# A change to a kernel

A Trainium2 kernel in raw Bass. Each change is traced through the code before it is run; then its result is given, and at the end why.

## The inputs

From the reference program:

~~~python
D_MODEL = 2048
BATCH = 1
SEQ = 256
DEPTH = 1
N_MIXERS = 2
N_HEADS = 16
HEAD_DIM = 128
N_KV_GROUPS = 4
HEADS_PER_GROUP = N_HEADS // N_KV_GROUPS
CMP_BLOCK = 32
CMP_STRIDE = 16
CMP_HIDDEN = 2 * HEAD_DIM
SEL_BLOCK = 64
SEL_TOPK = 16
WINDOW = 512
Q_BLOCK = 128
N_GATES = 3
KV_WIDTH = N_KV_GROUPS * HEAD_DIM
NSA_IN_COLS = N_HEADS * HEAD_DIM + 6 * KV_WIDTH + N_GATES * N_HEADS
REL_BUCKETS = 32
REL_MAX_DIST = 128
SSM_GROUP = 16
SSM_GROUPS = D_MODEL // SSM_GROUP
SSM_STATE = 64
D_FF = ((8 * D_MODEL + 2) // 3 + 255) // 256 * 256
N_NSA_LAYERS = (DEPTH + N_MIXERS - 1) // N_MIXERS
N_S5_LAYERS = DEPTH // N_MIXERS
RMS_EPS = 1e-6
NEG_INF = -1e30
FORCE_SCORE = 1e9
MIX_WIDTH = D_MODEL
BLOCK = 128
EPS = 1e-6
SWA_HEADS = 16
SWA_KV_HEADS = 2
SWA_HEAD_DIM = 64
SWA_GROUP = SWA_HEADS // SWA_KV_HEADS
WINDOW_2 = 128
MLA_HEADS = 8
MLA_Q_RANK = 384
MLA_KV_RANK = 128
MLA_NOPE_DIM = 128
MLA_ROPE_DIM = 64
MLA_V_DIM = 128
MLA_QK_DIM = MLA_NOPE_DIM + MLA_ROPE_DIM
def setup_inputs(seed=0):
    out = dict(first_inputs(seed))
    for name, value in second_inputs(seed + 1).items():
        if name != "x":
            out[name + "_2"] = value
    return out
def setup_inputs(seed=0):
    import zlib
    import numpy as np
    out = dict(_drawn_inputs(seed))
    spreads = {}
    factors = {'mix_norm_g': 7.388,
     'ffn_norm_g': 4.024,
     'final_norm_g': 2.806,
     'cmp_pos_k': 8.0,
     'b_mod_2': 3.729,
     'attn_norm_g_2': 8.0,
     'swa_sinks_2': 45.867,
     'rel_bias_2': 3.033,
     'mla_q_norm_g_2': 8.0,
     'mla_kv_norm_g_2': 8.0,
     'mlp_norm_g_2': 6.159,
     'final_norm_g_2': 7.775}
    for name, (base, spread) in spreads.items():
        noise = np.random.default_rng([zlib.crc32(name.encode()), seed]).standard_normal(out[name].shape)
        drawn = base * np.exp(spread * noise) if base else spread * noise
        out[name] = __import__('jax').numpy.asarray(drawn.astype(out[name].dtype))
    for name, factor in factors.items():
        out[name] = (out[name] * factor).astype(out[name].dtype)
    return out
~~~

## The kernel

This version passes the check below. Parts that the changes do not touch are left out, as marked.

~~~python
import math
from collections import deque
import numpy as np
import concourse.bass as bass
from concourse import mybir
F32 = mybir.dt.float32
F32R = mybir.dt.float32r
ALU = mybir.AluOpType
ACT = mybir.ActivationFunctionType
AX_X = mybir.AxisListType.X
S = 256
D = 2048
KT = D // 128
FF1 = 5632
FF2 = 8192
NEG = -1e30
EPS = 1e-6
NRAW = 4
KB = 1024
BASE = 16 * KB + 128
IN_NAMES = [
    "x", "rel_bias", "mix_norm_g", "ffn_norm_g", "final_norm_g", "nsa_w_in", "nsa_w_out",
# ... lines 23 to 32 left out
    def onehot(dist, far):
        t = np.zeros((33, len(dist)), np.float32)
        for i, d in enumerate(dist):
            if 0 <= d < far:
                t[bucket[d], i] = 1.0
            else:
                t[32, i] = 1.0
        return t
# ... lines 41 to 54 left out
WIDE = [("w", 0, 0, 0, 2 * S), ("w", 128, 1, 0, 2 * S)]
TOK512 = [("t0", 0, 0, 0, 512), ("t1", 0, 1, 0, 512)]
CMP = [("c", 0, 0, 0, 256)]
class Plan:
    def __init__(self):
        self.slabs, self.chunks, self.parts, self.order = [], [], [], []
        self.loads = []
        self.bank_turn = {}
        self.bank_count = {b: 0 for b in range(4, 8)}
    def slab(self, kind, arg, w, row0, kts, c0, ncol, groups, x, per=None, base=0, cols=None):
        per = per or max(1, min(8, 2048 // ncol))
        s = dict(tail={("down1z", 12): 1, ("out2", 12): 1, ("down2z", 12): 2}.get((kind, arg), 0), i=len(self.slabs), kind=kind, arg=arg, w=w, row0=row0, kts=kts, c0=c0, nc=ncol,
                 groups=groups, x=x, base=base, cols=cols or slice(c0, c0 + ncol), reg=len(self.slabs) % 2)
        s["list"] = [(s, k, min(per, kts - k), k + per >= kts) for k in range(0, kts, per)]
        self.slabs.append(s)
        return s
    def queue(self, *together):
        for i in range(max(len(s["list"]) for s in together)):
            for s in together:
                if i < len(s["list"]):
                    n = len(self.chunks)
                    _, _, nk, last = s["list"][i]
                    self.chunks.append(s["list"][i])
                    h = nk if nk == 4 and s["groups"] is WIDE else (nk + 1) // 2
                    for a, z in ((0, h), (h, nk)):
                        if z > a:
                            self.parts.append((n, a, z))
                    s["end"] = len(self.parts)
    def chain(self, chunks):
        for c in chunks:
            n = len(self.chunks)
            self.chunks.append(c)
            h = c[2] // 2
            self.parts += [(n, 0, h), (n, h, c[2])] if c[2] != 4 or c[1] == 0 else [(n, 0, 4)]
    def mix(self, some, others):
        first, *rest = [c for s in some for c in s["list"]]
        later = [c for s in others for c in s["list"]]
        self.chain([first] + [c for pair in zip(rest, later) for c in pair] + later[len(rest):])
    def uses(self, unit, *banks):
        for b in banks:
            self.bank_turn[unit, b] = self.bank_count[b]
            self.bank_count[b] += 1
    def put(self, *unit):
        self.order.append(unit)
XTILES = [(0, 2), (2, 4), (4, 8), (8, 12), (12, 16)]
XLOAD = {0: [0], 1: [1], 3: [2], 4: [3, 4]}
BANKS_OF = {"toep": (5, 7), "gates": (5,), "kcc": (4,), "vcc": (5,), "cscore": (6,), "cturn": (6,), "cmpturn": (4,),
            "scores": (4, 5), "turn": (6,), "values": (7,), "vrows": (5,), "xturn": (4, 5), "rowcast": (6,)}
def make_plan():
    P = Plan()
    slab, queue, put = P.slab, P.queue, P.put
    w = "nsa_w_in"
    nsa = {kind: [slab(kind, i, w, 0, KT, c + 256 * i, 256, WIDE, "h1") for i in range(2)]
           for kind, c in (("kc", 2048), ("vc", 2560), ("ks", 3072), ("kw", 4096))}
    nsa["vs"] = slab("vs", 0, w, 0, KT, 3584, 512, TOK512, "h1")
    nsa["gl"] = slab("gl", 0, w, 0, KT, 5120, 48, [("s", 0, 0, 0, 2 * S)], "h1")
    nsa["vw"] = slab("vw", 0, w, 0, KT, 4608, 512, TOK512, "h1")
    nsa["q"] = [slab("q", i, w, 0, KT, 256 * i, 256, WIDE, "h1") for i in range(8)]
    cmps = [dict(i=f"cmp{kv}", kind="cmp", arg=kv, w=("cmp_w1_k", "cmp_w1_v")[kv], row0=0, kts=32, c0=0, nc=256,
                 groups=CMP, x="z", tail=0, cols=slice(0, 256)) for kv in range(2)]
    for s in cmps:
        s["list"] = [(s, k, 8, k == 24) for k in range(0, 32, 8)]
    first, second = nsa["kc"]
# ... lines 118 to 129 left out
    def down(kind, w, row0, kts, x, pair=False):
        new = [slab(kind, 4 * i, w, row0, kts, 512 * i, 512, TOK512, x) for i in range(4)]
        if pair:
            queue(new[0], new[1])
        else:
            queue(new[0])
            queue(new[1])
        queue(new[2])
        queue(new[3])
        return new
# ... lines 140 to 157 left out
    W = "w_in_2"
# ... lines 159 to 168 left out
    def uq_columns(j):
        nope = [192 * h + c for h in (2 * j, 2 * j + 1) for c in range(128)]
        rope = [192 * h + 128 + c for h in (2 * j, 2 * j + 1) for c in range(64)]
        return nope + rope + [c ^ 32 for c in rope]
# ... lines 173 to 198 left out
    for n, (s, k, nk, _) in enumerate(P.chunks):
# ... lines 200 to 219 left out
    side, later, every = deque(), [], []
    st = dict(split=0, cursor=0, rate=1, due=0.0, parts=0, held=[], owed=0, gemv=0.0, credit=0.0)
# ... lines 222 to 241 left out
    def load(what, i):
        P.loads.append((what, i))
        put("load", len(P.loads) - 1)
        return len(P.loads) - 1
    def split():
        if st["split"] < len(P.parts):
            u = st["split"]
            n, a, _ = P.parts[u]
            if a == 0:
                load("w", n)
            put("split", u)
            st["split"] += 1
    def step():
        u = side.popleft()
        if u is None:
            return
        if callable(u):
            u()
        else:
            unit(*u)
    def flush_later():
        todo = later[:]
        later.clear()
        for u in todo:
            unit(*u)
    def tick():
        st["due"] += st["rate"]
        while st["due"] >= 1:
            st["due"] -= 1
            if side:
                step()
    def drain():
        while side:
            step()
    def next_gemv():
        if not gemvs:
            return
        p, j = gemvs.popleft()
        load("g", (p, j))
        put("gemv", p, j)
        if j == 15 and p in (1, 4):
            put("factors", p // 4)
        if j == 15 and p in (2, 5):
            put("gate", p)
    def ahead(s, k):
        if s["arg"] >= 2:
            return KT
        step = k // 4 * 2 + s["arg"]
        if step < 2:
            return (4 + k, 8 + k // 2)[step]
        return 11 + (step - 2) * 2 + (k % 4 >= 2)
# ... lines 293 to 306 left out
        elif x in ("h2", "h3", "h5"):
            while have[x] <= k:
                step()
    def row_half(s, h):
        put("half", s["i"], h)
        if s["kind"] == "down1z":
            put("gainhalf", s["arg"], h)
        else:
            put("sqhalf", 2 if s["kind"] == "out2" else 3, s["arg"], h)
    def idle(n):
        put("ones", n, P.bank_count[7])
    def finish_by_halves(s):
        which = {"down1z": "h4", "out2": "h6", "down2z": None}[s["kind"]]
# ... lines 320 to 341 left out
    def finish_slab(s):
# ... lines 343 to 351 left out
        if kind in ("kc", "vc", "ks", "kw", "q"):
            if have["rstd"]:
                put("feat", s["i"])
            else:
                unscaled.append(s["i"])
        if kind == "gl":
            side.extend([None, ("gates",)])
        elif kind == "ka":
            side.extend([None] * 3 + [("vrows",)])
        elif kind == "out1":
            put("sumsq", 0, m0)
            side.extend([None] * 3 + [("xturn", "h3", m0)])
            if m0 == 12:
# ... lines 365 to 433 left out
    def run(*ss):
        for _ in range(sum(len(s["list"]) for s in ss)):
            run_chunk()
# ... lines 437 to 451 left out
    every.extend(lambda i=i: put("table_in", i, st["cursor"]) for i in range(4))
# ... lines 453 to 455 left out
    drain()
    st["gemv"] = 0.0
    run(*nsa["ks"], *nsa["kw"], *cmps)
    st["gemv"] = 0.4
    run(nsa["vs"], nsa["gl"], nsa["vw"])
    side.extend([("kcc",), ("vcc",)])
    run(*nsa["q"][0:2])
    drain()
    got = {"h2": [], "h5": []}
    P.split_no, P.put_no = {}, {}
    hl_end = {"h2": nsa_end, "h5": in2_end}
    def hl_free(x, k):
        return hl_end[x] - (3 - k // 4 if x == "h2" else 0)
    P.hl_free = hl_free
    def flush(x):
        while got[x] and st["parts"] >= hl_free(x, got[x][0]):
            ks = [got[x].pop(0)]
            while got[x] and len(ks) < 4 and got[x][0] // 4 == ks[0] // 4:
                ks.append(got[x].pop(0))
            for k in ks:
                P.split_no[x, k] = st["splits"] + 1
            st["splits"] += 1
            if x == "h2":
                P.h2_splits = st["splits"]
            put("hsplit", x, ks[0], len(ks))
            have[x] = ks[-1] + 1
    st["splits"] = st["puts"] = 0
    flushing.append("h2")
    def branches(i):
        return 1 if i >= 24 else 2
    def attention(at, lo, n, last, x):
        for i in range(lo, n + 3 if last else n):
            if i >= 1:
                def s0(i=i):
                    if i - 1 < n and at + i > 1:
                        put("soft3", at + i - 1)
                    if i >= 2 and i - 2 < n:
                        unit("turn", at + i - 2, 0)
                side.append(s0)
            def s1(i=i):
                if i < n:
                    unit("scores", at + i)
                    put("soft1", at + i)
            side.append(s1)
            def s2(i=i):
                if 0 <= i - 2 < n and branches(at + i - 2) == 2:
                    unit("turn", at + i - 2, 1)
                if i < n:
                    put("soft2", at + i)
                    if at + i == 0:
                        put("soft3", 0)
            side.append(s2)
            if i >= 3:
                def s3(i=i):
                    unit("values", at + i - 3)
                    put("out", at + i - 3)
                    k = i - 3
                    if at + k == 31:
                        put("warm", 1)
                    if st["parts"] >= hl_free(x, k) and (x == "h2" or k >= 8):
                        flush(x)
                        st["puts"] += 1
                        P.put_no[at + k] = st["puts"]
                        have[x] = k + 1
                    else:
                        got[x].append(k)
                side.append(s3)
    st["rate"], st["gemv"] = 1.3, 0.0
    for g in range(4):
        side.extend([None, None, ("cscore", g), None, None, None, ("cturn", g)])
        attention(0, 4 * g, 4 * g + 4, g == 3, "h2")
        if g < 3:
            run(*nsa["q"][2 * g + 2:2 * g + 4])
    st["rate"] = 1.6
    run(out1[0], out1[1])
    st["credit"] = 0.0
# ... lines 532 to 568 left out
    def __init__(self, e):
        self.e, self.seen = e, {}
    def wait_ge(self, sem, v):
        if v > self.seen.get(sem.num, 0):
            self.seen[sem.num] = v
            self.e.wait_ge(sem, v)
def build(nc, A, out):
    P = make_plan()
    ORDER, SLABS, CHUNKS, PARTS = P.order, P.slabs, P.chunks, P.parts
# ... lines 578 to 584 left out
    def sem(name):
        return nc.alloc_semaphore(name)
    def sb(name, shape, dt=F32, offset=None):
        size = int(np.prod(shape[1:])) * 4
        if offset is None:
            offset = at[0]
            at[0] += (size + 31) // 32 * 32
        return nc.alloc_sbuf_tensor_at("m_" + name, shape, dt, offset=offset)
# ... lines 593 to 598 left out
    gates = sb("gates", [128, 3, 16, 4])
# ... lines 600 to 610 left out
    SK = sb("SK", [128, 8, 4])
# ... lines 612 to 627 left out
    X = sb("X", [128, 2, D], offset=big_at)
    HL = sb("HL", [128, KT, 2, S], F32R)
    HI, LO = HL[:, :, 0, :], HL[:, :, 1, :]
    RAW = [sb(f"RAW{i}", [128, 2048]) for i in range(NRAW)]
    WHI = [sb(f"WHI{i}", [128, 1024], F32R) for i in range(4)]
    WLO = [sb(f"WLO{i}", [128, 1024], F32R) for i in range(4)]
    acc_at = at[0]
    CROW = sb("CROW", [128, D])
    U = at[0]
    assert U + 76 * KB <= 229344, (U, 229344 - U)
    def un(name, shape, kb, dt=F32):
        return sb(name, shape, dt, offset=U + int(kb * KB))
    OH = un("OH", [33, 768], 16)
# ... lines 641 to 650 left out
    kcT = un("kcT", [128, 4, S], 60)
    vcT = un("vcT", [128, 4, S], 64)
    hidV = un("hidV", [128, 2, 4, 32], 66)
    gsum = un("gsum", [128, 2, 48], 67)
    Z = un("Z", [128, 32, 60], 68)
    ZR = [un(f"ZR{i}", [128, 256], 60 + 4 * i) for i in range(2)]
    ZHL = [un(f"ZHL{i}", [128, 32, 2, 60], 32 * i, F32R) for i in range(2)]
# ... lines 658 to 660 left out
    HIDH = un("HIDH", [128, 24, S], 0, F32R)
    HIDL = un("HIDL", [128, 24, S], 24, F32R)
    H3 = un("H3", [128, KT, 2, S], 0, F32R)
    H3H, H3L = H3[:, :, 0, :], H3[:, :, 1, :]
    HXH = un("HXH", [128, 8, S], 32, F32R)
    HXL = un("HXL", [128, 8, S], 40, F32R)
    SA = [un(f"SA{i}", [128, 4, S], 48 + 4 * i) for i in range(2)]
    HT = [un(f"HT{i}", [128, 4, S], 56 + 4 * i) for i in range(2)]
    JUNKX = un("JUNKX", [128, D], 48)
    GROW = un("GROW", [128, D], 64)
    JUNK = un("JUNK", [128, 512], 72)
    GATED = un("GATED", [128, 2, 512], 72)
    XG = un("XG", [128, 2, D], 0)
    XGT = un("XGT", [128, KT, S], 16)
    qaT = un("qaT", [128, 8, S], 0)
    Kpad = un("Kpad", [128, 2, 2, S], 8)
    Vpad2 = un("Vpad2", [128, 2, 2, 2, 128], 12)
    CQH = un("CQH", [128, 4, S], 16, F32R)
    CQL = un("CQL", [128, 4, S], 20, F32R)
# ... lines 680 to 687 left out
    CSQ = un("CSQ", [128, 4, S], 52)
# ... lines 689 to 693 left out
    YROW = un("YROW", [128, 2, D], 48)
# ... lines 695 to 697 left out
    region = [nc.alloc_psum_tensor(f"region{i}", [128, 2, 512], F32) for i in range(2)]
    bank = {i: nc.alloc_psum_tensor(f"bank{i}", [128, 512], F32) for i in range(4, 8)}
    ss = bank[6][:, 0:S]
    gate_rows = [nc.dram_tensor(n, [D], F32, kind="Internal").ap() for n in ("gate_out2", "gate_down2")]
    toep = [nc.dram_tensor(n, [16, 384], F32, kind="Internal").ap() for n in ("toepA", "toepB")]
    cols, bmod, posT = consts[:, 0:100], consts[:, 100:196], consts[:, 196:260]
# ... lines 704 to 706 left out
    l_ident, l_gain, l_consts, l_tabs, l_w2 = [sem(n) for n in ("l_ident", "l_gain", "l_consts", "l_tabs", "l_w2")]
# ... lines 708 to 716 left out
    p_kcc, p_vcc, p_cscore, p_cturn, p_scores, p_turn, p_values, p_vrows, p_latent, p_xturn, p_row = [sem(n) for n in (
        "p_kcc", "p_vcc", "p_cscore", "p_cturn", "p_scores", "p_turn", "p_values", "p_vrows", "p_latent", "p_xturn", "p_row")]
    b_out = {b: sem(f"b_out{b}") for b in range(4, 8)}
# ... lines 720 to 725 left out
        "v_set", "v_h1", "v_feat", "v_scaled", "v_lo", "v_x", "v_mod", "v_rstd", "v_vzero", "v_pc0", "v_cmp", "v_cp")]
    v_nm, v_sk, v_step, v_p, v_hsplit, v_h3, v_hid, v_hidlo, v_ht, v_norm, v_gained, v_stat, v_spread = [sem(n) for n in (
        "v_nm", "v_sk", "v_step", "v_p", "v_hsplit", "v_h3", "v_hid", "v_hidlo", "v_ht", "v_norm", "v_gained", "v_stat", "v_spread")]
    v_gates, v_sinks, v_latlo, v_rope, v_gmul, v_yg, v_store = [sem(n) for n in (
        "v_gates", "v_sinks", "v_latlo", "v_rope", "v_gmul", "v_yg", "v_store")]
    a_zhi, a_cright, a_gelu, v_zlo = [sem(n) for n in ("a_zhi", "a_cright", "a_gelu", "v_zlo")]
    o_z = sem("o_z")
    a_rowsq = sem("a_rowsq")
    a_gl, a_gates, v_gsum, v_hidv = [sem(n) for n in ("a_gl", "a_gates", "v_gsum", "v_hidv")]
    o_zero = sem("o_zero")
    free_sem = {0: r_out[0], 1: r_out[1], "x": v_x}
    def halves(s):
        return [region[s["reg"]][:, b, :] for b in range(2)]
    def left(s):
        return region[s["reg"]][:, :, 0:S]
    def right(s):
        return region[s["reg"]][:, :, S:2 * S]
    def stacked(u, n):
        return WHI[u % 4][:, 0:96 * n].rearrange("p (k a n) -> p k a n", k=n, a=2)
    def by_token(t, n):
        a = t[:, :]
        return bass.AP(tensor=a.tensor, offset=a.offset, ap=[list(a.ap[0]), [0, n], [1, S]])
    def spread(a, n):
        return bass.AP(tensor=a.tensor, offset=a.offset, ap=[list(d) for d in a.ap] + [[0, n]])
    def from_right(a, first, n, jump=1):
        return bass.AP(tensor=a.tensor, offset=a.offset + first, ap=[list(d) for d in a.ap[:-1]] + [[-jump, n]])
    def block_sums(half):
        return bank[4][:, 256:496].rearrange("p (m h c) -> p m h c", m=2, h=2)[:, :, half, :]
    def two(b):
        return b[:, :].rearrange("p (m s) -> p m s", m=2)
    def name_slab(kind, arg=0):
        return next(s for s in SLABS if s["kind"] == kind and s["arg"] == arg)
    def freed(kind, arg=0):
        s = name_slab(kind, arg)
        return free_sem[s["free"][0]], s["free"][1]
    def ready(kind, arg=0):
        s = name_slab(kind, arg)
        return v_feat, s["feat"]
    def turn_no(unit, b):
        return P.bank_turn[unit, b]
    def filled(unit, b):
        return P.bank_turn[unit, b] + 1
    def head_tile(i):
        return ("h2", i) if i < 16 else ("h5", i - 16)
    def turned(i, br):
        return 2 * i + br + 1 if i < 24 else 48 + i - 24 + 1
    def tensor_program(e):
        w = Waits(e)
        w.wait_ge(v_set, 1)
        for _ in range(10):
            e.matmul(bank[7][:, 0:128], ones[:, :], ones[:, :], start=True, stop=True)
        def bank_empty(unit, b):
            w.wait_ge(b_out[b], turn_no(unit, b))
        def tile_of(s, kx):
            x = s["x"]
            if x == "z":
                xh, xl = ZHL[s["arg"]][:, kx, 0, :], ZHL[s["arg"]][:, kx, 1, :]
            elif x == "h1":
                n = next(i for i, (a, z) in enumerate(XTILES) if a <= kx < z)
                w.wait_ge(a_h1, n + 1)
                w.wait_ge(v_h1, n + 1)
                xh, xl = HI[:, kx, :], LO[:, kx, :]
            elif x in ("h2", "h5"):
                if (x, kx) in P.split_no:
                    w.wait_ge(a_hsplit, P.split_no[x, kx])
                    w.wait_ge(v_hsplit, P.split_no[x, kx])
                else:
                    w.wait_ge(b_out[7], filled(("values", kx + (16 if x == "h5" else 0)), 7))
                xh, xl = HI[:, kx, :], LO[:, kx, :]
            elif x == "h3":
                w.wait_ge(b_out[4 + kx % 4 // 2], filled(("xturn", "h3", kx // 4 * 4), 4 + kx % 4 // 2))
                xh, xl = H3H[:, kx, :], H3L[:, kx, :]
            elif x in ("h4", "h6"):
                w.wait_ge(a_norm, kx + (1 if x == "h4" else 17))
                w.wait_ge(v_norm, kx + (1 if x == "h4" else 17))
                xh, xl = HI[:, kx, :], LO[:, kx, :]
            elif x in ("hid1", "hid2"):
                w.wait_ge(a_hid, s["hid0"] + kx // 2 + 1)
                w.wait_ge(v_hidlo, s["hid0"] + kx // 2 + 1)
                if x == "hid2":
                    xh, xl = HIDH[:, kx, :], HIDL[:, kx, :]
                elif kx < 16:
                    xh, xl = HI[:, kx, :], LO[:, kx, :]
                else:
                    xh, xl = HXH[:, kx - 16, :], HXL[:, kx - 16, :]
            else:
                m = kx if x == "cq" else 3
                if x == "cq":
                    w.wait_ge(*freed("cq"))
                else:
                    w.wait_ge(v_latlo, 1)
                xh, xl = CQH[:, m, :], CQL[:, m, :]
            return xh, xl
# ... lines 819 to 836 left out
        def weights(n, kk, half=0):
# ... lines 838 to 888 left out
            if by_halves and half == 0:
                if fin:
                    mm.then_inc(p_first, 1)
            elif kk == z - 1:
                mm.then_inc(p_part, 1)
        def scores(i):
            w.wait_ge(b_out[4], turn_no(("scores", i), 4))
            w.wait_ge(b_out[5], turn_no(("scores", i), 5))
            if i < 16:
                g = i // 4
                w.wait_ge(*ready("ks", g // 2))
                w.wait_ge(*ready("kw", g // 2))
                w.wait_ge(*ready("q", i // 2))
                pairs = [lambda blk, n, kT=kT: [(qT[:, i, 128 * blk:128 * blk + 128], kT[:, g, 0:n])] for kT in (ksT, kwT)]
            elif i < 24:
                h = i - 16
                w.wait_ge(*freed("qa", h // 2))
                w.wait_ge(*freed("ka"))
                w.wait_ge(o_zero, 2)
                pairs = [lambda blk, n, par=par: [(qaT[:, h, 128 * blk:128 * blk + 128], Kpad[:, h // 4, par, 0:n])] for par in range(2)]
            else:
                h = i - 24
                w.wait_ge(v_rope, 2 + h // 2)
                w.wait_ge(*freed("ukv", h // 2))
                pairs = [lambda blk, n: [(qnT[:, h, 128 * blk:128 * blk + 128], knT[:, h, 0:n]),
                                         (qrT[:, h // 2, 128 * blk:128 * blk + 128], KRpad[:, h % 2, 0:n])]]
            for br, pair in enumerate(pairs):
                for blk, bk, o, n in ((0, bank[4], 128 * br, 128), (1, bank[5], 256 * br, 256)):
                    pr = pair(blk, n)
                    for j, (lhs, rhs) in enumerate(pr):
                        mm = e.matmul(bk[:, o:o + n], lhs, rhs, start=j == 0, stop=j == len(pr) - 1, skip_group_check=True)
            mm.then_inc(p_scores, 1)
        def turn(i, br):
            q = (i if i < 16 else i - 16) % 3
            sp = SP1[q] if i < 16 else SP2[q]
            w.wait_ge(v_p, i + 1)
            w.wait_ge(b_out[6], turn_no(("turn", i, br), 6))
            for dst, src in ((0, 512 + 128 * br), (128, 256 * br), (256, 256 * br + 128)):
                tp = e.transpose(bank[6][:, dst:dst + 128], sp[:, src:src + 128], ident[:, :])
            tp.then_inc(p_turn, 1)
        def values(i):
# ... lines 930 to 934 left out
            if i < 16:
                g = i // 4
                w.wait_ge(*freed("vs"))
                w.wait_ge(*freed("vw"))
                w.wait_ge(b_out[5], filled(("vcc",), 5))
                w.wait_ge(b_out[6], filled(("turn", i, 1), 6))
                mm.append((o[:, 0:S], Vpad[:, i, :], PcT[:, g, :]))
                v = [lambda k, t=t: t[:, k, 128 * g:128 * g + 128] for t in (vs, vw)]
            elif i < 24:
                w.wait_ge(b_out[5], filled(("vrows",), 5))
                w.wait_ge(b_out[6], filled(("turn", i, 1), 6))
                v = [lambda k, par=par: Vpad2[:, (i - 16) // 4, par, k, :] for par in range(2)]
            else:
                w.wait_ge(b_out[6], filled(("turn", i, 0), 6))
                v = [lambda k: vb[:, k, 128 * (i - 24):128 * (i - 24) + 128]]
            for br, vv in enumerate(v):
                mm.append((o[:, 0:S], vv(0), pt[:, br, 0:256]))
                mm.append((o[:, 128:S], vv(1), pt[:, br, 256:384]))
            for j, (dst, lhs, rhs) in enumerate(mm):
                ins = e.matmul(dst, lhs, rhs, start=j == 0, stop=j == len(mm) - 1, skip_group_check=True)
            ins.then_inc(p_values, 1)
        def rows_turned(which, m0, halves=(0, 1)):
            src = XG if which == "h4" else X
# ... lines 958 to 1061 left out
    def quarter(which, m0, h):
        if which == "h4":
            return v_gained, m0 // 2 + h + 1
        return v_x, name_slab("out1" if which == "h3" else "out2", m0)["x0"] + h + 1
    def product_no(x, m):
        return (m + 1 if m < 2 else m // 2 + 2) + (9 if x == "h6" else 0)
    def turned_no(which, m0):
        return {"h3": 0, "h4": 4, "h6": 8}[which] + m0 // 4 + 1
    def hid_buffers_free(w, s):
        h = s["hid"]
        if h < 12:
            w.wait_ge(p_part, P.out1_end)
        elif h < 22:
            w.wait_ge(p_part, P.down1_end[0])
        elif h < 34:
            w.wait_ge(p_part, P.out2_end)
        else:
            w.wait_ge(p_part, P.down2_end[0 if h < 44 else 1])
    def hid_tiles(s):
        k = 2 * s["arg"]
        if s["kind"] == "relu":
            return HIDH[:, k:k + 2, :], HIDL[:, k:k + 2, :]
        return (HI[:, k:k + 2, :], LO[:, k:k + 2, :]) if k < 16 else (HXH[:, k - 16:k - 14, :], HXL[:, k - 16:k - 14, :])
    def quarter_of(pair, h):
        return pair[h % 4 // 2][:, 2 * (h % 2):2 * (h % 2) + 2, :]
    def feat_tiles(s):
        k = 2 * s["arg"]
        return {"kc": kcT, "vc": vcT, "ks": ksT, "kw": kwT, "q": qT, "qa": qaT}[s["kind"]][:, k:k + 2, :]
    def softmax_parts(i):
        return [(br if blk else 2 + br, 256 * br if blk else 512 + 128 * br, 128 * (blk + 1), br, blk)
                for br in range(1 if i >= 24 else 2) for blk in (1, 0)]
    def unit_buffers(i):
        local = i if i < 16 else i - 16
        return local, (SP1 if i < 16 else SP2)[local % 3], stat[:, local % 3, :, :]
    def raw_of(what, index):
        n = load_no[what, index]
        return RAW[n % NRAW], l_raw[n % NRAW], 16 * (n // NRAW + 1)
    load_no = {x: n for n, x in enumerate(P.loads)}
    def sum_read(r):
        return b_out[6], filled(("sum", r), 6)
    out_rows = out[0].rearrange("(t p) d -> p t d", p=128)
    def scalar_program(e):
# ... lines 1104 to 1108 left out
        def root(dst, src, n):
            return e.activation(dst, src, ACT.Sqrt, bias=epsc[:, 0:1], scale=1.0 / n)
# ... lines 1111 to 1176 left out
        for u in ORDER:
# ... lines 1178 to 1224 left out
            elif name == "gates":
                w.wait_ge(b_out[5], filled(("gates",), 5))
                w.wait_ge(v_rstd, 1)
                for b in range(2):
# ... lines 1229 to 1236 left out
                for kv in range(2):
                    for par in range(2):
                        ins = e.activation(Vpad2[:, kv, par, :, 64 * par:64 * par + 64], src[:, :, 64 * kv:64 * kv + 64], ACT.Copy)
                ins.then_inc(b_out[5], 1)
            elif name == "zsplit":
                kv, = arg
                w.wait_ge(o_z, kv + 1)
                e.activation(ZHL[kv][:, :, 0, :], Z[:, :, :], ACT.Copy).then_inc(a_zhi, 1)
            elif name == "cmpend":
                kv, = arg
                w.wait_ge(p_part, slab_end[f"cmp{kv}"])
                e.activation(ZR[kv][0:120, :], bank[4][0:120, 0:256], ACT.Copy).then_inc(b_out[4], 1)
            elif name == "cmpturn":
# ... lines 1250 to 1252 left out
            elif name == "gelu":
                kv, = arg
                w.wait_ge(b_out[4], filled(("cmpturn", kv), 4))
                src = dst = hidT[:, kv, :, :]
                if kv == 1:
                    w.wait_ge(v_hidv, 1)
                    src, dst = src.rearrange("p k (g c) -> p k g c", g=4), hidV[:, :, :, 0:15]
                e.activation(dst, src, ACT.Gelu_apprx_tanh).then_inc(a_gelu, 1)
            elif name == "kcc":
                w.wait_ge(p_kcc, 1)
# ... lines 1263 to 1392 left out
            elif name == "store":
# ... lines 1394 to 1398 left out
                w.wait_ge(v_store, 3 * h + 2)
                e.dma_start(out_rows[:, h, 512:1024], YROW[:, h, 512:1024]).then_inc(l_out, 16)
    def vector_program(e):
        w = Waits(e)
        e.memset(ones[:, :], 1.0).then_inc(v_set, 1)
        e.memset(eps2c[:, :], EPS * EPS).then_inc(v_set, 1)
        e.memset(epsc[:, :], EPS).then_inc(v_set, 1)
        e.memset(eps192c[:, :], 192 * EPS)
        e.memset(rela[32:33, :], NEG).then_inc(v_set, 1)
        e.memset(relb[32:33, :], NEG).then_inc(v_set, 1)
        n_step, n_gated = [0], [0]
        def step(ins):
            ins.then_inc(v_step, 1)
            n_step[0] += 1
        def stepped():
            w.wait_ge(v_step, n_step[0])
        def add_rows(s, hs):
            kind, reg = s["kind"], halves(s)
            c = slice(128 * s["arg"], 128 * s["arg"] + 512)
            if kind in ("out1", "down1", "down1z"):
# ... lines 1419 to 1421 left out
                for h in hs:
                    e.tensor_tensor(X[:, h, c], reg[h][:, :], X[:, h, c], ALU.add).then_inc(v_x, 1)
            else:
                if kind == "out2":
# ... lines 1426 to 1516 left out
        for u in ORDER:
# ... lines 1518 to 1527 left out
            elif name == "split":
# ... lines 1529 to 1535 left out
                    w.wait_ge(p_part, u - 3)
                if CHUNKS[n][0]["kind"] == "gl":
                    both = stacked(u, z - a)
                    e.tensor_tensor(both[:, :, 1, :], raw[:, a * ncol:z * ncol].rearrange("p (k n) -> p k n", n=48),
                                    both[:, :, 0, :].bitcast(F32), ALU.subtract).then_inc(v_lo, 1)
                    continue
                m = (z - a) * ncol
                e.tensor_tensor(WLO[u % 4][:, 0:m], raw[:, a * ncol:z * ncol], WHI[u % 4][:, 0:m].bitcast(F32),
                                ALU.subtract).then_inc(v_lo, 1)
            elif name == "evac":
                evac(SLABS[arg[0]])
            elif name == "half":
                s, h = SLABS[arg[0]], arg[1]
# ... lines 1549 to 1553 left out
            elif name == "feat":
                s = SLABS[arg[0]]
                dst = feat_tiles(s)
                w.wait_ge(r_out[s["reg"]], s["free"][1])
                w.wait_ge(b_out[6], filled(("rowcast", 0), 6))
                e.scalar_tensor_tensor(dst, dst, 128.0 ** -0.5 if s["kind"] == "q" else 1.0, by_token(rstd, 2), ALU.mult,
                                       ALU.mult).then_inc(v_feat, 1)
# ... lines 1561 to 1571 left out
            elif name == "gemv":
                p, j = arg
                c = 16 * p + j
                raw, landing, value = raw_of("g", (p, j))
                w.wait_ge(landing, value)
                w.wait_ge(a_cact, 1)
                w.wait_ge(l_consts, 16)
                e.tensor_tensor_reduce(out=raw[:, :], in0=raw[:, :], in1=CROW[:, :], scale=1.0, scalar=bmod[:, c:c + 1],
                                       op0=ALU.mult, op1=ALU.add, accum_out=mod[:, c:c + 1]).then_inc(v_mod, 1)
            elif name == "gates":
                w.wait_ge(p_gates, 1)
                halves_of = bank[5][:, 0:192].rearrange("p (b a c) -> p b a c", b=2, a=2)
                e.tensor_copy(gsum[:, :, :], halves_of[:, :, 0, :]).then_inc(v_gsum, 1)
                w.wait_ge(v_gsum, 1)
                e.tensor_tensor(gsum[:, :, :], halves_of[:, :, 1, :], gsum[:, :, :], ALU.add).then_inc(b_out[5], 1)
            elif name == "zsplit":
                kv, = arg
                w.wait_ge(o_z, kv + 1)
                w.wait_ge(a_zhi, kv + 1)
                e.tensor_tensor(ZHL[kv][:, :, 1, :], Z[:, :, :], ZHL[kv][:, :, 0, :].bitcast(F32), ALU.subtract).then_inc(v_zlo, 1)
            elif name == "cmpturn":
                kv, = arg
                w.wait_ge(p_cmpturn, kv + 1)
                w.wait_ge(a_cright, kv + 1)
                e.tensor_tensor(hidT[:, kv, :, :], block_sums(0), hidT[:, kv, :, :], ALU.add).then_inc(b_out[4], 1)
                if kv == 0:
                    w.wait_ge(o_z, 2)
                    e.memset(hidV[:, :, :, :], 0.0).then_inc(v_hidv, 1)
            elif name == "vcc":
                e.memset(Vpad[:, :, :], 0.0).then_inc(v_vzero, 1)
                w.wait_ge(v_vzero, 1)
                w.wait_ge(p_vcc, 1)
                for g in range(4):
# ... lines 1605 to 1647 left out
            elif name == "soft1":
                i, = arg
                local, sp, stt = unit_buffers(i)
                w.wait_ge(p_scores, i + 1)
                if local >= 3:
                    w.wait_ge(p_turn, turned(i - 3, 1 if i - 3 < 24 else 0))
# ... lines 1654 to 1661 left out
                    w.wait_ge(v_sinks, 1)
                else:
                    w.wait_ge(l_rope, 48)
                    w.wait_ge(v_rstd, 3)
                for j, o, n, br, blk in softmax_parts(i):
                    src = bank[5][:, 256 * br:256 * br + 256] if blk else bank[4][:, 128 * br:128 * br + 128]
                    if i < 24:
                        table = biasA[:, i, :] if i < 16 else biasB[:, 2 * (i - 16) + br, :]
                        bias = from_right(table, 255, 256) if blk else from_right(table, 127, 128)
                    else:
                        bias = causal[:, :] if blk else causal[:, 128:256]
                    ins = e.tensor_tensor_reduce(
                        out=sp[:, o:o + n], in0=src, in1=bias,
                        scale=1.0 if i < 24 else rstdl[:, blk:blk + 1], scalar=SK[:, i - 16, j:j + 1] if 16 <= i < 24 else -3.0e38,
                        op0=ALU.add, op1=ALU.max, accum_out=stt[:, 0, j:j + 1])
                    if br == (1 if i < 24 else 0):
                        ins.then_inc(b_out[5 if blk else 4], 1)
                w.wait_ge(b_out[4], filled(("scores", i), 4))
                some = slice(0, 4) if i < 24 else slice(0, 3, 2)
                e.tensor_scalar(stt[:, 1, some], stt[:, 0, some], -1.0, None, ALU.mult).then_inc(v_nm, 1)
                if 16 <= i < 24:
                    w.wait_ge(v_nm, i + 1)
                    e.tensor_tensor(stt[:, 4, :], stt[:, 1, :], SK[:, i - 16, :], ALU.add).then_inc(v_sk, 1)
            elif name == "soft3":
                i, = arg
# ... lines 1687 to 1798 left out
                def low(k):
                    w.wait_ge(a_norm, base + k + 1)
                    e.scalar_tensor_tensor(LO[:, k, :], HT[k % 8 // 4][:, k % 4, :], mod[:, sh + k:sh + k + 1],
                                           HI[:, k, :].bitcast(F32), ALU.add, ALU.subtract).then_inc(v_norm, 1)
# ... lines 1803 to 1837 left out
    def gpsimd_program(e):
# ... lines 1839 to 1844 left out
        e.dma_start(relb[0:32, :], A["rel_bias_2"]).then_inc(l_tabs, 16)
        e.dma_start(sinkr[:, :], bass.AP(tensor=sk.tensor, offset=sk.offset, ap=[[0, 128], [1, 16]])).then_inc(l_tabs, 16)
        e.dma_start(w2[:, 0, :, :], A["cmp_w2_k"][0].rearrange("(k p) n -> p k n", p=128)).then_inc(l_w2, 16)
        e.dma_start(w2[:, 1, :, :], A["cmp_w2_v"][0].rearrange("(k p) n -> p k n", p=128)).then_inc(l_w2, 16)
        def row_of(a):
            return bass.AP(tensor=a.tensor, offset=a.offset, ap=[[0, 128], [1, D]])
        def from_table(t, h0, n):
            return bass.AP(tensor=t.tensor, offset=t.offset + 1 + h0 * 384, ap=[[1, 128], [384, n], [1, 256]])
        for name, *arg in ORDER:
            if name == "table_out":
                t, c = arg
                w.wait_ge(b_out[5], filled(("toep",), 5))
                w.wait_ge(b_out[7], filled(("toep",), 7))
                w.wait_ge(p_part, part_end[c - 1])
                e.dma_start(toep[t], (R16a, R16b)[t][:, :]).then_inc(l_table[t], 16)
            elif name == "makez":
                kv, = arg
                src = (kcT, vcT)[kv][:, :, :]
                ps, z = posT[:, 32 * kv:32 * kv + 32], Z[:, :, :]
                w.wait_ge(*ready(("kc", "vc")[kv], 1))
                w.wait_ge(l_consts, 16)
                w.wait_ge(a_zhi, kv)
                w.wait_ge(v_zlo, kv)
                for g in range(4):
                    win = bass.AP(tensor=src.tensor, offset=src.offset + S * g, ap=[list(src.ap[0]), [1, 32], [16, 15]])
                    pos = bass.AP(tensor=ps.tensor, offset=ps.offset, ap=[list(ps.ap[0]), [1, 32], [0, 15]])
                    o = bass.AP(tensor=z.tensor, offset=z.offset + 15 * g, ap=[list(z.ap[0]), [60, 32], [1, 15]])
                    ins = e.tensor_tensor(o, win, pos, ALU.add)
                ins.then_inc(o_z, 1)
            elif name == "table_in":
                i, c = arg
                w.wait_ge(l_table[0], 16)
                w.wait_ge(p_part, part_end[c - 1])
                e.dma_start(biasA[:, 4 * i:4 * i + 4, :], from_table(toep[0], 4 * i, 4)).then_inc(l_biasA, 16)
            elif name == "xload":
# ... lines 1880 to 1883 left out
            elif name == "out" and arg == [15]:
                w.wait_ge(p_values, 16)
                e.dma_start(GROW[:, :], row_of(A["final_norm_g"][0])).then_inc(l_row[0], 16)
            elif name == "gate":
# ... lines 1888 to 1915 left out
    def chunk_of(t, first, cells):
        return bass.AP(tensor=t.tensor, offset=t.offset + first, ap=[[cells, 128], [1, cells]])
# ... lines 1918 to 1952 left out
        def _(e):
            tensor_program(e)
        @block.scalar
        def _(e):
            scalar_program(e)
        @block.vector
        def _(e):
            vector_program(e)
        @block.gpsimd
        def _(e):
            gpsimd_program(e)
        @block.sync
        def _(e):
            sync_program(e)
def lay_out(inputs):
    arrays = {n: np.ascontiguousarray(inputs[n]) for n in IN_NAMES}
    P = make_plan()
# ... lines 1970 to 1972 left out
        for n, (s, k, nk, _) in enumerate(P.chunks):
# ... lines 1974 to 1994 left out
def kernel(**inputs):
# ... lines 1996 to 2000 left out
    A = {}
    for name, a in arrays.items():
        A[name] = nc.dram_tensor(f"in_{name}", a.shape, F32, kind="ExternalInput").ap()
    out = nc.dram_tensor("out_y", (1, S, D), F32, kind="ExternalOutput").ap()
# ... lines 2005 to 2008 left out
~~~

## The check

Each version is built for the chip and then run in the instruction-level simulator with its race detector on. The run must end, and the outputs must be finite and agree with the reference within bounds. A version can fail by a data race, a semaphore race, a deadlock, NaN or inf, wrong values, a read of memory that it has not written, or a refusal by the build. The simulator fills memory that was never written with NaN and refuses most reads of bytes that still belong to an earlier tile.

## Change 1, to the kernel above

~~~diff
--- before.py
+++ after.py
@@ -87,9 +87,8 @@
             h = c[2] // 2
             self.parts += [(n, 0, h), (n, h, c[2])] if c[2] != 4 or c[1] == 0 else [(n, 0, 4)]
     def mix(self, some, others):
-        first, *rest = [c for s in some for c in s["list"]]
-        later = [c for s in others for c in s["list"]]
-        self.chain([first] + [c for pair in zip(rest, later) for c in pair] + later[len(rest):])
+        pairs = zip([c for s in some for c in s["list"]], [c for s in others for c in s["list"]])
+        self.chain([c for pair in pairs for c in pair])
     def uses(self, unit, *banks):
         for b in banks:
             self.bank_turn[unit, b] = self.bank_count[b]
@@ -107,7 +106,7 @@
     nsa = {kind: [slab(kind, i, w, 0, KT, c + 256 * i, 256, WIDE, "h1") for i in range(2)]
            for kind, c in (("kc", 2048), ("vc", 2560), ("ks", 3072), ("kw", 4096))}
     nsa["vs"] = slab("vs", 0, w, 0, KT, 3584, 512, TOK512, "h1")
-    nsa["gl"] = slab("gl", 0, w, 0, KT, 5120, 48, [("s", 0, 0, 0, 2 * S)], "h1")
+    nsa["gl"] = slab("gl", 0, w, 0, KT, 5120, 48, [("s", 0, 0, 0, 2 * S)], "h1", per=16)
     nsa["vw"] = slab("vw", 0, w, 0, KT, 4608, 512, TOK512, "h1")
     nsa["q"] = [slab("q", i, w, 0, KT, 256 * i, 256, WIDE, "h1") for i in range(8)]
     cmps = [dict(i=f"cmp{kv}", kind="cmp", arg=kv, w=("cmp_w1_k", "cmp_w1_v")[kv], row0=0, kts=32, c0=0, nc=256,
@@ -355,7 +354,7 @@
             else:
                 unscaled.append(s["i"])
         if kind == "gl":
-            side.extend([None, ("gates",)])
+            side.extend([None] * 5 + [("gates",)])
         elif kind == "ka":
             side.extend([None] * 3 + [("vrows",)])
         elif kind == "out1":
@@ -459,6 +458,7 @@
     st["gemv"] = 0.4
     run(nsa["vs"], nsa["gl"], nsa["vw"])
     side.extend([("kcc",), ("vcc",)])
+    st["gemv"] = 0.0
     run(*nsa["q"][0:2])
     drain()
     got = {"h2": [], "h5": []}
@@ -522,7 +522,7 @@
                 side.append(s3)
     st["rate"], st["gemv"] = 1.3, 0.0
     for g in range(4):
-        side.extend([None, None, ("cscore", g), None, None, None, ("cturn", g)])
+        side.extend([None] * (2 if g else 0) + [("cscore", g), None, None, None, ("cturn", g)])
         attention(0, 4 * g, 4 * g + 4, g == 3, "h2")
         if g < 3:
             run(*nsa["q"][2 * g + 2:2 * g + 4])
@@ -729,8 +729,9 @@
     v_gates, v_sinks, v_latlo, v_rope, v_gmul, v_yg, v_store = [sem(n) for n in (
         "v_gates", "v_sinks", "v_latlo", "v_rope", "v_gmul", "v_yg", "v_store")]
     a_zhi, a_cright, a_gelu, v_zlo = [sem(n) for n in ("a_zhi", "a_cright", "a_gelu", "v_zlo")]
-    o_z = sem("o_z")
+    v_z = sem("v_z")
     a_rowsq = sem("a_rowsq")
+    v_warm, p_warm = sem("v_warm"), sem("p_warm")
     a_gl, a_gates, v_gsum, v_hidv = [sem(n) for n in ("a_gl", "a_gates", "v_gsum", "v_hidv")]
     o_zero = sem("o_zero")
     free_sem = {0: r_out[0], 1: r_out[1], "x": v_x}
@@ -772,8 +773,15 @@
     def tensor_program(e):
         w = Waits(e)
         w.wait_ge(v_set, 1)
-        for _ in range(10):
+        for _ in range(7):
             e.matmul(bank[7][:, 0:128], ones[:, :], ones[:, :], start=True, stop=True)
+        w.wait_ge(v_warm, 1)
+        for _ in range(4):
+            e.matmul(bank[7][:, :], WLO[3][:, 0:128], WLO[3][:, 0:512], start=True, stop=True)
+        for _ in range(4):
+            for h in range(2):
+                e.matmul(bank[6 + h][:, :], WLO[3][64 * h:64 * h + 64, 0:128], WLO[3][64 * h:64 * h + 64, 0:512], start=True, stop=True)
+        e.matmul(bank[7][:, :], WLO[3][:, 0:128], WLO[3][:, 0:512], start=True, stop=True).then_inc(p_warm, 1)
         def bank_empty(unit, b):
             w.wait_ge(b_out[b], turn_no(unit, b))
         def tile_of(s, kx):
@@ -905,7 +913,13 @@
                 w.wait_ge(*freed("qa", h // 2))
                 w.wait_ge(*freed("ka"))
                 w.wait_ge(o_zero, 2)
-                pairs = [lambda blk, n, par=par: [(qaT[:, h, 128 * blk:128 * blk + 128], Kpad[:, h // 4, par, 0:n])] for par in range(2)]
+                for blk, o, n in ((0, 0, 128), (1, 128, 256)):
+                    for par in range(2):
+                        rows = slice(64 * par, 64 * par + 64)
+                        mm = e.matmul(bank[4 + par][:, o:o + n], qaT[rows, h, 128 * blk:128 * blk + 128], Kpad[rows, h // 4, par, 0:n],
+                                      start=blk == 0, stop=True, skip_group_check=True)
+                mm.then_inc(p_scores, 1)
+                return
             else:
                 h = i - 24
                 w.wait_ge(v_rope, 2 + h // 2)
@@ -943,7 +957,13 @@
             elif i < 24:
                 w.wait_ge(b_out[5], filled(("vrows",), 5))
                 w.wait_ge(b_out[6], filled(("turn", i, 1), 6))
-                v = [lambda k, par=par: Vpad2[:, (i - 16) // 4, par, k, :] for par in range(2)]
+                for k, c in ((0, 0), (1, 128)):
+                    for par in range(2):
+                        out_rows = slice(64 * par, 64 * par + 64)
+                        ins = e.matmul(o[out_rows, c:S], Vpad2[:, (i - 16) // 4, par, k, out_rows], pt[:, par, 2 * c:S + c],
+                                       start=k == 0, stop=k == 1, skip_group_check=True)
+                ins.then_inc(p_values, 1)
+                return
             else:
                 w.wait_ge(b_out[6], filled(("turn", i, 0), 6))
                 v = [lambda k: vb[:, k, 128 * (i - 24):128 * (i - 24) + 128]]
@@ -1240,7 +1260,7 @@
                 ins.then_inc(b_out[5], 1)
             elif name == "zsplit":
                 kv, = arg
-                w.wait_ge(o_z, kv + 1)
+                w.wait_ge(v_z, kv + 1)
                 e.activation(ZHL[kv][:, :, 0, :], Z[:, :, :], ACT.Copy).then_inc(a_zhi, 1)
             elif name == "cmpend":
                 kv, = arg
@@ -1406,6 +1426,7 @@
         e.memset(eps192c[:, :], 192 * EPS)
         e.memset(rela[32:33, :], NEG).then_inc(v_set, 1)
         e.memset(relb[32:33, :], NEG).then_inc(v_set, 1)
+        e.memset(WLO[3][:, 0:512], 1.0).then_inc(v_warm, 1)
         n_step, n_gated = [0], [0]
         def step(ins):
             ins.then_inc(v_step, 1)
@@ -1539,6 +1560,8 @@
                     e.tensor_tensor(both[:, :, 1, :], raw[:, a * ncol:z * ncol].rearrange("p (k n) -> p k n", n=48),
                                     both[:, :, 0, :].bitcast(F32), ALU.subtract).then_inc(v_lo, 1)
                     continue
+                if u == 3:
+                    w.wait_ge(p_warm, 1)
                 m = (z - a) * ncol
                 e.tensor_tensor(WLO[u % 4][:, 0:m], raw[:, a * ncol:z * ncol], WHI[u % 4][:, 0:m].bitcast(F32),
                                 ALU.subtract).then_inc(v_lo, 1)
@@ -1578,6 +1601,20 @@
                 w.wait_ge(l_consts, 16)
                 e.tensor_tensor_reduce(out=raw[:, :], in0=raw[:, :], in1=CROW[:, :], scale=1.0, scalar=bmod[:, c:c + 1],
                                        op0=ALU.mult, op1=ALU.add, accum_out=mod[:, c:c + 1]).then_inc(v_mod, 1)
+            elif name == "makez":
+                kv, = arg
+                src = (kcT, vcT)[kv][:, :, :]
+                ps, z = posT[:, 32 * kv:32 * kv + 32], Z[:, :, :]
+                w.wait_ge(*ready(("kc", "vc")[kv], 1))
+                w.wait_ge(l_consts, 16)
+                w.wait_ge(a_zhi, kv)
+                w.wait_ge(v_zlo, kv)
+                for g in range(4):
+                    win = bass.AP(tensor=src.tensor, offset=src.offset + S * g, ap=[list(src.ap[0]), [1, 32], [16, 15]])
+                    pos = bass.AP(tensor=ps.tensor, offset=ps.offset, ap=[list(ps.ap[0]), [1, 32], [0, 15]])
+                    o = bass.AP(tensor=z.tensor, offset=z.offset + 15 * g, ap=[list(z.ap[0]), [60, 32], [1, 15]])
+                    ins = e.tensor_tensor(o, win, pos, ALU.add)
+                ins.then_inc(v_z, 1)
             elif name == "gates":
                 w.wait_ge(p_gates, 1)
                 halves_of = bank[5][:, 0:192].rearrange("p (b a c) -> p b a c", b=2, a=2)
@@ -1586,7 +1623,7 @@
                 e.tensor_tensor(gsum[:, :, :], halves_of[:, :, 1, :], gsum[:, :, :], ALU.add).then_inc(b_out[5], 1)
             elif name == "zsplit":
                 kv, = arg
-                w.wait_ge(o_z, kv + 1)
+                w.wait_ge(v_z, kv + 1)
                 w.wait_ge(a_zhi, kv + 1)
                 e.tensor_tensor(ZHL[kv][:, :, 1, :], Z[:, :, :], ZHL[kv][:, :, 0, :].bitcast(F32), ALU.subtract).then_inc(v_zlo, 1)
             elif name == "cmpturn":
@@ -1595,7 +1632,7 @@
                 w.wait_ge(a_cright, kv + 1)
                 e.tensor_tensor(hidT[:, kv, :, :], block_sums(0), hidT[:, kv, :, :], ALU.add).then_inc(b_out[4], 1)
                 if kv == 0:
-                    w.wait_ge(o_z, 2)
+                    w.wait_ge(v_z, 2)
                     e.memset(hidV[:, :, :, :], 0.0).then_inc(v_hidv, 1)
             elif name == "vcc":
                 e.memset(Vpad[:, :, :], 0.0).then_inc(v_vzero, 1)
@@ -1665,6 +1702,9 @@
                     w.wait_ge(v_rstd, 3)
                 for j, o, n, br, blk in softmax_parts(i):
                     src = bank[5][:, 256 * br:256 * br + 256] if blk else bank[4][:, 128 * br:128 * br + 128]
+                    by_branch = 16 <= i < 24
+                    if by_branch:
+                        src = bank[4 + br][:, 128:384] if blk else bank[4 + br][:, 0:128]
                     if i < 24:
                         table = biasA[:, i, :] if i < 16 else biasB[:, 2 * (i - 16) + br, :]
                         bias = from_right(table, 255, 256) if blk else from_right(table, 127, 128)
@@ -1674,9 +1714,11 @@
                         out=sp[:, o:o + n], in0=src, in1=bias,
                         scale=1.0 if i < 24 else rstdl[:, blk:blk + 1], scalar=SK[:, i - 16, j:j + 1] if 16 <= i < 24 else -3.0e38,
                         op0=ALU.add, op1=ALU.max, accum_out=stt[:, 0, j:j + 1])
-                    if br == (1 if i < 24 else 0):
+                    if by_branch and not blk:
+                        ins.then_inc(b_out[4 + br], 1)
+                    elif not by_branch and br == (1 if i < 24 else 0):
                         ins.then_inc(b_out[5 if blk else 4], 1)
-                w.wait_ge(b_out[4], filled(("scores", i), 4))
+                w.wait_ge(b_out[5 if by_branch else 4], filled(("scores", i), 5 if by_branch else 4))
                 some = slice(0, 4) if i < 24 else slice(0, 3, 2)
                 e.tensor_scalar(stt[:, 1, some], stt[:, 0, some], -1.0, None, ALU.mult).then_inc(v_nm, 1)
                 if 16 <= i < 24:
@@ -1857,20 +1899,6 @@
                 w.wait_ge(b_out[7], filled(("toep",), 7))
                 w.wait_ge(p_part, part_end[c - 1])
                 e.dma_start(toep[t], (R16a, R16b)[t][:, :]).then_inc(l_table[t], 16)
-            elif name == "makez":
-                kv, = arg
-                src = (kcT, vcT)[kv][:, :, :]
-                ps, z = posT[:, 32 * kv:32 * kv + 32], Z[:, :, :]
-                w.wait_ge(*ready(("kc", "vc")[kv], 1))
-                w.wait_ge(l_consts, 16)
-                w.wait_ge(a_zhi, kv)
-                w.wait_ge(v_zlo, kv)
-                for g in range(4):
-                    win = bass.AP(tensor=src.tensor, offset=src.offset + S * g, ap=[list(src.ap[0]), [1, 32], [16, 15]])
-                    pos = bass.AP(tensor=ps.tensor, offset=ps.offset, ap=[list(ps.ap[0]), [1, 32], [0, 15]])
-                    o = bass.AP(tensor=z.tensor, offset=z.offset + 15 * g, ap=[list(z.ap[0]), [60, 32], [1, 15]])
-                    ins = e.tensor_tensor(o, win, pos, ALU.add)
-                ins.then_inc(o_z, 1)
             elif name == "table_in":
                 i, c = arg
                 w.wait_ge(l_table[0], 16)
~~~

### Trace

1. The hunks, in order.
- `mix`: interleaves two chunk lists by `zip`, without the lone first chunk or the tail.
- Slab `gl`: `per=16`, so fewer chunks and parts.
- `finish_slab`: `gates` is queued behind five `None` steps instead of one.
- `st["gemv"] = 0.0` before `run(*nsa["q"][0:2])`.
- `cscore` of g=0 loses its two leading `None` steps.
- `o_z` becomes `v_z`; `v_warm` and `p_warm` are new.
- PE prologue: 7 matmuls on `ones`, then f32r matmuls from `WLO[3]` into banks 6 and 7.
- `scores`, i 16..23: K=64 row tiles, branch 0 to bank 4, branch 1 to bank 5.
- `values`, i 16..23: M=64 column tiles into `o`.
- `zsplit` and `cmpturn`: waits renamed to `v_z`.
- Vector prologue: memset of `WLO[3][:, 0:512]`; split u=3 waits `p_warm`.
- `makez` moves from gpsimd to vector.
- `soft1`: reads by branch, with its `b_out[4]`/`b_out[5]` increments and final wait changed.

2. `mix`. Does `zip` lose chunks? The run line is `run(*nsa["ks"], *nsa["kw"], *cmps)`. Each 256-column slab has `per` = min(8, 2048//256) = 8 and two chunks over 16 k tiles; four slabs give 8. Each cmp has 4 chunks, so two give 8. If those are the mixed lists (the call itself is left out), old order is s0,s1,c0,...,s7,c6,c7 and new order is s0,c0,...,s7,c7: 16 chunks each. The first cmp chunk comes one place earlier. It waits on the producer count `v_zlo`, so earlier use delays PE rather than exposing unwritten `ZHL`. Where `makez` and `zsplit` enter ORDER is left out.

3. `gl`. Does a chunk of 16 fit? RAW needs 16*48 = 768 of 2048 cells. `queue` gives h = 17//2 = 8, so parts (0,8) and (8,16). `stacked(u, 8)` takes 96*8 = 768 of 1024 WHI columns, and the vector view covers 8*48 = 384 raw cells rearranged as k by 48. The old plan had four parts of four tiles. `end` is `len(self.parts)`, and `run` sums `len(s["list"])`, so both follow the new count. `weights` and `run_chunk` are partly left out.

4. Side queue changes. The five `None` steps delay `gates`, which remains ahead of the later-appended `kcc` and `vcc`. `drain()` empties the list before attention. `cscore` 0 starts after `q` 0 and 1 have run and kcc/vcc have been emitted; heads 0..3 are in those two slabs. Bank turns come from counters, so moved units retain consistent turn numbers. Fewer gemvs before attention leaves more for later; how the plan exhausts them is left out.

5. Warm-up memory. Who writes `WLO[3]` before PE reads it? `e.memset(WLO[3][:, 0:512], 1.0).then_inc(v_warm, 1)` writes all 128 partitions and columns 0..511. PE waits `v_warm` 1, then reads columns 0:128 and 0:512 at most. The tag's next writer is vector at u=3, after `w.wait_ge(p_warm, 1)`. That increment is on the last warm matmul. Its start is not tied to any split, so there is no cycle: vector memset, PE, vector split 3.

6. Warm-up banks. Row tiles at partitions 0 and 64 run concurrently. The Trainium skill (PSUM) warns that different row tiles must not write one bank together. Here h=0 writes bank 6 and h=1 writes bank 7. Repeated writes into one bank use the same row tile. The bracketing full-row matmuls occupy all rows, so they do not form a disjoint row-tile pair. N is 512 fp32 columns, 2048 bytes: one bank exactly. Later printed uses of banks 6 and 7 begin with PE. Float32r row-tile legality is not settled by the Trainium skill; the operands match in dtype and start at 0 or 64.

7. `scores`, i=16. The PE order is blk0/par0 to bank 4 [0:128], blk0/par1 to bank 5 [0:128], then blk1/par0 and blk1/par1 to columns 128:384. Again each row tile owns one bank. Does `start=blk == 0` make blk1 add stale data? The start clears the bits of the whole bank in all four quadrants and sets columns 0..127 only. Columns 128..383 have clear bits, so blk1 overwrites. The last column is 383, below 512. The order holds within a row tile, and the TensorE page states that tiled matmuls also end in program order, so the increment on the last mm covers bank 4 too. i=20 takes `Kpad[..., 1, ...]`, and i=23 likewise.

8. Does halving the contraction keep the product? The old call multiplied all 128 rows of `qaT` by `Kpad[..., par, ...]` with `o_zero` awaited. The name and the matching `Vpad2` write at `64 * par` imply rows outside the par half are zero. The Kpad copy is left out; under that layout the removed terms are zero.

9. `values`. ACT writes `Vpad2[:, kv, par, :, 64 * par:64 * par + 64]`, exactly the `out_rows` columns read. For k=0, rhs is `pt[:, par, 0:256]` to 0:256; for k=1, `pt[:, par, 256:384]` to 128:256. These equal the old `0:256` and `256:384`. Would par1's start erase par0's sum? Par0 covers quadrants 0-1, par1 quadrants 2-3; bits clear by written quadrant, so no. Column tiles in one bank on disjoint partitions are allowed. The local name `out_rows` lies inside `values`; the store code in `scalar_program` still sees the outer one.

10. `soft1`, i=16. `softmax_parts` gives (br0,blk1), (br0,blk0), (br1,blk1), (br1,blk0). Sources are bank 4 [128:384], bank 4 [0:128], then the same in bank 5. These match step 7 for blk sizes 256 and 128. Increments come after the second and fourth operations: one for bank 4, one for bank 5, each after its last read. The statistic read then waits `b_out[5]` at `filled(("scores", i), 5)`, raised by the fourth operation, which follows all four `accum_out` writes in the FIFO. For i=24 the old path remains: last blk0 raises bank 4. Could another increment satisfy the bank 5 wait early? The next tenant's PE write waits for this turn first, so no.

11. `makez` on vector. The old waits moved with it: ready, `l_consts`, `a_zhi`, `v_zlo`. For kv=0 the last two are zero; for kv=1 they are 1, so Z's readers are finished. This needs vector's `zsplit 0` before `makez 1` in ORDER, and the kc/vc feats before each makez. Those puts are left out; nothing printed inverts them. Four writes at offsets 0, 15, 30, 45 cover the 60 columns; the increment is on the last of a strict FIFO. Windows end at 14*16+31 = 255, inside S. All operands start at partition 0 in SBUF.

12. Did gpsimd lose an ordering it needed? `hidV` at 66 KB overlaps vcT, and its memset waits `v_z` 2. `ZR` overlaps kcT and vcT; `cmpend` waits `p_part` at the cmp end, which follows zsplit. The GROW DMA over 64..72 KB waits `p_values` 16, long after the cmp matmuls consumed Z's splits. `table_in` retains its `l_table` and `p_part` waits; biasA's address is left out. All printed `o_z` waits were renamed.

13. Weighing. No fault follows from printed lines. Remaining exposure is the hidden placement of makez/zsplit, now both on one in-order engine, and the float32r warm-up operands. The riskiest new access is blk1's non-start write into banks 4 and 5; the blk0 `start=blk == 0` closes it by clearing the bank bits, while separate banks per row tile close the collision. The forecast is a pass.

Verdict before the run: it passes the check (chance of passing: 73 in 100).

### Result

The version was refused by the build.

~~~text
AssertionError: memset: ap has dtype dt.float32r, which MEMSET cannot write (the compiler back end fails NEFF generation with NCC_IXCG864, an ISA check); memset a float32 bitcast of the access pattern instead, ap.bitcast(dt.float32), which fills it with the constant's float32 bits (a float32r matmul truncates the low 12 mantissa bits of whatever the tile holds)
  line 2033, in kernel: build(nc, A, out)
  line 1986, in build: @block.vector
  line 1988, in _: vector_program(e)
  line 1429, in vector_program: e.memset(WLO[3][:, 0:512], 1.0).then_inc(v_warm, 1)
~~~

## Trying a fix

The build refuses `e.memset(WLO[3][:, 0:512], 1.0).then_inc(v_warm, 1)`, a line that the change added to `vector_program`: its output access pattern has dtype float32r, which MEMSET cannot write. The dtype comes from `WLO = [sb(f"WLO{i}", [128, 1024], F32R) for i in range(4)]`. Step 5 followed the bytes and the waits but not the dtype. A repair can fill the same 512 columns through a float32 view and leave the float32r operands of the warm-up matmuls alone. The bitcast belongs on the memset, because retyping `WLO` would also retype the low halves that real matmuls read. The constant 1.0 has zero low mantissa bits, so the truncation that the message mentions changes nothing. The other printed memsets have outputs that are either printed as float32 tiles or were there before the change.

~~~diff
--- before.py
+++ after.py
@@ -1427,5 +1427,5 @@
         e.memset(rela[32:33, :], NEG).then_inc(v_set, 1)
         e.memset(relb[32:33, :], NEG).then_inc(v_set, 1)
-        e.memset(WLO[3][:, 0:512], 1.0).then_inc(v_warm, 1)
+        e.memset(WLO[3][:, 0:512].bitcast(F32), 1.0).then_inc(v_warm, 1)
         n_step, n_gated = [0], [0]
         def step(ins):
~~~

The memset now writes float32 words to the same bytes, as the message advises, and `v_warm` and `p_warm` still order it before the matmuls and split 3. Space, counts and waits are unchanged. What remains is what the build had not reached: the 64-row float32r warm-up matmuls, the row and column tiles of heads 16 to 23, and the left-out places of `makez` and `zsplit`. None shows a fault, so a pass is likelier than not. Chance of passing: 80 in 100.

The patched version passed the check.

The run confirms that the float32 view ends the refusal and that the rest of change 1, its float32r row tiles included, passes the check; the patched version was not run on a chip. The patch cures the fault for the check. It adds no wait and gives up no part of the change, since the same 512 columns are filled and the matmuls still read float32r. The hunks were tested together, so none is proven alone. The try was wrong that the build had not reached the warm-up matmuls and the tiles of heads 16 to 23: `tensor_program(e)` is called before `vector_program(e)`, so the build had already emitted those matmuls.

## Why change 1 failed

The deciding rule comes from the message: the dtype of the output access pattern decides whether MEMSET may write it, and a slice of a float32r buffer is still float32r. The assertion is raised while `vector_program(e)` is being built, before any simulation.

Before the change no printed line had a memset of `WLO`. The printed warm-up used only `ones`, and the printed writes to `WLO` are `tensor_tensor` results.

On a chip. The build refuses this version, so no program exists and nothing reaches a chip.

The trace in hindsight. Step 5 went wrong. It checked partitions, columns, order and the next writer of the new memset, but took it for granted that MEMSET may write the tile's dtype. The declaration ending in `F32R` is printed, and the split's subtraction reads `WHI[u % 4][:, 0:m].bitcast(F32)`, so the dtype was in view. The rule itself had to be known from the builder.

Step 6 did raise float32r, but only for the matmul operands, and step 13 carried that narrower doubt into its forecast of a pass, which was wrong. The patched version keeps those operands and passes the check. Step 5 also calls `WLO[3]` a tag; it is a buffer allocated by `sb`, guarded here by `v_warm` and `p_warm`.

To carry over. When a change adds a memset, read the dtype of its output access pattern and check that MEMSET may write it. To memset a float32r tile, use a float32 bitcast of the access pattern.
